# Two-layer transformer with four gated sequence mixers and squared-ReLU feed-forward

A Trainium2 kernel in Tile, and a series of changes to it. Each change is traced through the code, then its result is given.

Each weight chunk of 1024 columns is loaded by a sync DMA into one of three `wr` buffers. Unless `chunk` is called with `split` False, ScalarE copies it to a float32r high part `wh`, and VectorE writes the rest, the weights minus `wh`, back into the same buffer. TensorE then accumulates three products per block in PSUM: high times high, low times high, and high times low. A `Dual` buffer has two tensors at one offset, float32 `raw.f` and float32r `raw[:]`, and in `chunk` every read uses the view that last wrote the bytes. Waits between engines and DMAs come from tracked accesses, and `layer` runs the mixers, the output projection and four feed-forward groups in program order.

## The inputs

The reference program's inputs, by name, type and shape:

~~~text
x: float32 [1, 512, 1024]
positions: int32 [1, 512]
norm_mix: float32 [2, 1024]
w_in: float32 [2, 1024, 10032]
b_gate: float32 [2, 4096]
nsa_cmp_pos_k: float32 [2, 32, 64]
nsa_cmp_pos_v: float32 [2, 32, 64]
nsa_cmp_wk1: float32 [2, 2048, 256]
nsa_cmp_wk2: float32 [2, 256, 64]
nsa_cmp_wv1: float32 [2, 2048, 256]
nsa_cmp_wv2: float32 [2, 256, 64]
gla_w_alpha: float32 [2, 16, 256]
gla_b_alpha: float32 [2, 256]
gla_norm: float32 [2, 128]
fox_b_f: float32 [2, 8]
w_branch: float32 [2, 4, 512, 1024]
w_out: float32 [2, 1024, 1024]
norm_ff: float32 [2, 1024]
w_ff1: float32 [2, 1024, 4096]
w_ff2: float32 [2, 4096, 1024]
norm_final: float32 [1024]
~~~

## The kernel

This version passes the check below. Parts that the changes do not touch are left out, as marked.

~~~python
import sys
import numpy as np
import concourse.bass as bass
import concourse.tile as tile
from concourse import mybir
F32 = mybir.dt.float32
F32R = mybir.dt.float32r
I32 = mybir.dt.int32
BF16 = mybir.dt.bfloat16
AF = mybir.ActivationFunctionType
OP = mybir.AluOpType
AX = mybir.AxisListType.X
PSUM = bass.MemoryType.PSUM
DRAM = bass.MemoryType.DRAM
P = 128
S = 512
D = 1024
KT = 8
EPS = 1e-6
NEG = -1.0e30
MAGIC = 12582912.0
TWO_PI_A = 6.28125
TWO_PI_B = 0.001934051513671875
TWO_PI_C = 1.2556659646e-06
HPI = 1.5707963267948966
PI = 3.1415925
LN_SET = "natural_log_exp_and_others"
C_GMIX, C_GFF, C_BG, C_BA, C_GN, C_BF, C_PEK, C_PEV = 0, 8, 16, 48, 50, 51, 52, 68
C_GF = 84
NSMALL = 92
K_ID, K_INV, K_NI, K_ONE = 0, 128, 129, 137
K_U, K_MC, K_MF, K_B2 = 0, 128, 256, 384
NCONST = 137 + 128
GLA_LEVELS = (64, 32, 16, 8, 4, 2)
def fb(ap):
    return ap.bitcast(F32)
class Dual:
    def __init__(self, f, r):
        self._f, self._r, self.live = f, r, True
    @property
    def f(self):
        assert self.live
        return self._f
    def __getitem__(self, i):
        assert self.live
        return self._r[i]
class Kern:
    def __init__(self, tc, A, out, depth, dbg=None):
        self.tc, self.nc, self.A, self.out, self.depth = tc, tc.nc, A, out, depth
        self.dbg = dbg or {}
        self.pools = []
        self.trace = None
        self.cidx = 0
    TAGS = dict(wh=(2, 1024), yh=(5, 512), gt=(2, 512), v2=(4, 512), v3=(4, 768), A=(5, 512), Q1=(3, 512),
                Q2=(2, 512), m=(2, 512), r=(3, 512), p=(4, 512), sh=(3, 512), sm=(5, 64), sx=(6, 16), ng=(4,
                32), bc=(6, 1), rb=(1, 512), rt=(1, 4), hid=(1, 256), qk=(3, 512), G=(2, 512))
    def t(self, tag, cols=512, dt=F32, parts=P):
        bufs, mx = self.TAGS[tag]
        assert cols <= mx
        self.n = getattr(self, "n", 0) + 1
        return self.sb.tile([parts, cols], dt, name=f"{tag}_{self.n}", tag=tag, bufs=bufs)
    DUAL = dict(wr=(3, 1024), yl=(6, 512), e=(6, 512))
    def duals(self):
        nc = self.nc
        total = sum(n * c * 4 for n, c in self.DUAL.values())
        base = (nc.sbuf_base + 31) // 32 * 32
        self.arena = nc.alloc_sbuf_tensor("arena", [P, total // 4], F32)
        self.ring = {}
        for tag, (n, c) in self.DUAL.items():
            bufs = []
            for i in range(n):
                f = nc.alloc_sbuf_tensor_at(f"{tag}{i}f", [P, c], F32, offset=base)
                r = nc.alloc_sbuf_tensor_at(f"{tag}{i}r", [P, c], F32R, offset=base)
                bufs.append([f, r, None])
                base += c * 4
            self.ring[tag] = [0, bufs]
    def tr(self, tag):
        return self.dual(tag) if tag in self.DUAL else self.t(tag, 512, F32R)
    def dual(self, tag):
        r = self.ring[tag]
        b = r[1][r[0] % len(r[1])]
        r[0] += 1
        if b[2] is not None:
            b[2].live = False
        b[2] = Dual(b[0], b[1])
        return b[2]
    def ps(self, tag, cols=512):
        self.n = getattr(self, "n", 0) + 1
        return self.pp.tile([P, cols], F32, name=f"p{tag}_{self.n}", tag="ps" + tag,
                            bufs=self.BANKS[tag])
    def const(self, name, shape, dt=F32):
        return self.cp.tile(shape, dt, name=name, bufs=1)
    def mm(self, o, l, r, start, stop=True):
        i = self.nc.tensor.matmul(o, l, r, start=start, stop=stop, skip_group_check=True)
        if self.trace is not None:
            f = sys._getframe(1)
            b = f.f_back
            self.trace[i.ins.name] = f"{f.f_code.co_name}:{f.f_lineno}<{b.f_code.co_name}:{b.f_lineno} c{self.cidx}"
    def debug(self, name, ap, part=None):
        if name in self.dbg:
            dst = self.dbg[name]
            self.nc.sync.dma_start(dst if part is None else dst[part], ap)
    BANKS = dict(d=2, s=6)
    HI = 2000
    def hi(self):
        return self.tc.high_priority(self.HI)
    def build(self):
        tc = self.tc
        self.duals()
        with tc.tile_pool(name="cp", bufs=1) as cp, tc.tile_pool(name="sb", bufs=1) as sb, \
                tc.tile_pool(name="pp", bufs=1, space=PSUM) as pp, \
                tc.tile_pool(name="dr", bufs=1, space=DRAM) as dr:
            self.cp, self.sb, self.pp, self.dr = cp, sb, pp, dr
            self.xs = dr.tile([P, KT, S], F32, name="xs")
# ... lines 115 to 122 left out
    def load_x(self, src):
        x = []
        for k in range(KT):
            xk = self.sb.tile([P, S], F32, name=f"x{k}", tag=f"mx{k}", bufs=1)
            self.nc.sync.dma_start(xk[:], src[:, k, :])
            x.append(xk)
        return x
    def load_small(self, l):
        self.small = self.sb.tile([P, NSMALL], F32, name="small", tag="small", bufs=1)
        self.nc.sync.dma_start(self.small[:], self.A["small"][l])
# ... lines 133 to 145 left out
    def setup_more(self):
# ... lines 147 to 171 left out
        for i in range(4):
            b = self.const(f"B{i}", [P, S], F32R)
            nc.gpsimd.memset(fb(b[:]), 0.0)
            if i < 2:
                nc.gpsimd.memset(fb(b[64:96, :]), -1.0)
            else:
                nc.gpsimd.memset(fb(b[96:128, :]), -1.0)
            self.B.append(b)
        self.KC, self.VC = [], []
        for i in range(2):
            v = self.const(f"VC{i}", [P, P])
            k = self.const(f"KC{i}", [P, 192])
            nc.gpsimd.memset(v[:], 0.0)
            nc.gpsimd.memset(k[:], 0.0)
            self.VC.append(v)
            self.KC.append(k)
        posi = self.t("m", S, I32)
        nc.sync.dma_start(posi[:], A["pos"][0:1, :].to_broadcast([P, S]))
        ang = self.t("p")
        nc.vector.tensor_copy(ang[:], posi[:])
        nc.vector.tensor_scalar(ang[:], ang[:], cst[:, K_INV:K_INV + 1], None, OP.mult)
        n = self.t("p")
        nc.vector.tensor_scalar(n[:], ang[:], 1.0 / (2 * np.pi), MAGIC, OP.mult, OP.add)
        nc.vector.tensor_scalar(n[:], n[:], -MAGIC, None, OP.add)
        for c in (TWO_PI_A, TWO_PI_B, TWO_PI_C):
            nc.vector.scalar_tensor_tensor(ang[:], n[:], -c, ang[:], OP.mult, OP.add)
        nc.vector.tensor_scalar(ang[:], ang[:], -PI, PI, OP.max, OP.min)
        self.Sn = self.const("Sn", [P, S])
        self.Cn = self.const("Cn", [P, S])
        nc.scalar.activation(self.Sn[:], ang[:], AF.Sin)
        nc.scalar.activation(n[:], ang[:], AF.Abs)
        nc.vector.tensor_scalar(n[:], n[:], -1.0, HPI, OP.mult, OP.add)
        last = nc.scalar.activation(self.Cn[:], n[:], AF.Sin)
        self.Sc = self.const("Sc", [P, 32])
        self.Cc = self.const("Cc", [P, 32])
        for d, s in ((self.Sc, self.Sn), (self.Cc, self.Cn)):
            nc.vector.memset(d[:], 0.0)
            nc.vector.tensor_copy(d[:, 0:31], s[:, 31:S:16])
        self.back_to_exp(last)
    def back_to_exp(self, last):
        with self.tc.high_priority():
            ld = self.nc.scalar.preload_act_table_set(LN_SET)
        self.order(last, ld)
    def order(self, a, b):
        self.tc.add_manual_dep(b.ins, a.ins.name,
                               mybir.DependencyInfo(mybir.DependencyClass.NoSync, mybir.DependencyReason.DATA),
                               reason="table order")
    def sp(self, l, c, n=1, rows=slice(0, P)):
        return self.small[rows, c:c + n]
    def chunk(self, split=True):
        nc = self.nc
        i = self.cidx
        self.cidx += 1
        with self.tc.high_priority(4000 if i == 0 else 2000):
            raw = self.dual("wr")
            nc.sync.dma_start(raw.f[:], self.A["w"][i])
            if not split:
                return raw.f[:]
            wh = self.t("wh", 1024, F32R)
            nc.scalar.activation(wh[:], raw.f[:], AF.Copy)
            nc.vector.tensor_sub(raw[:], raw.f[:], fb(wh[:]))
        return wh, raw
    def mtile(self, xh, xl):
        wh, wl = self.chunk()
        o = self.ps(self.dtag)
        n = len(xh)
        for k in range(n):
            s = slice(k * P, (k + 1) * P)
            self.mm(o[:], wh[:, s], xh[k][:], k == 0, False)
            self.mm(o[:], wl[:, s], xh[k][:], False, False)
            self.mm(o[:], wh[:, s], xl[k][:], False, k == n - 1)
        return o
    def mhalves(self, xh, xl):
        wh, wl = self.chunk()
        for h in range(2):
            t = slice(h * 256, h * 256 + 256)
            o = self.ps(self.dtag, 256)
            for k in range(KT):
                s = slice(k * P, (k + 1) * P)
                self.mm(o[:], wh[:, s], xh[k][:, t], k == 0, False)
                self.mm(o[:], wl[:, s], xh[k][:, t], False, False)
                self.mm(o[:], wh[:, s], xl[k][:, t], False, k == KT - 1)
            yield o, t
    def vproducts(self, bank):
        acc = [self.ps(bank) for _ in range(2)]
        for half in range(2):
            wh, wl = self.chunk()
            for k in range(4):
                for t in range(4):
                    o = acc[t // 2][:, (t % 2) * 256:(t % 2) * 256 + 256]
                    kk = half * 4 + k
                    s = slice(k * 256, (k + 1) * 256)
                    ts = slice(t * P, (t + 1) * P)
                    self.mm(o, self.hh[kk][:, ts], wh[:, s], kk == 0 and t % 2 == 0, False)
                    self.mm(o, self.hl[kk][:, ts], wh[:, s], False, False)
                    self.mm(o, self.hh[kk][:, ts], wl[:, s], False, kk == 7)
        return acc
    def vtiles(self, evac, acc=None):
        acc = acc or self.vproducts("d")
        with self.hi():
            for t in range(4):
                evac(t, acc[t // 2][:, (t % 2) * 256:(t % 2) * 256 + 256])
    def rms(self, x, bank, early, in_psum=False):
        nc = self.nc
        acc = self.t("m")
        add = nc.vector.tensor_add if early else nc.gpsimd.tensor_add
        for k in range(KT):
            if k == 0:
                nc.scalar.activation(acc[:], x[k][:], AF.Square)
            else:
                sq = self.t("p")
                nc.scalar.activation(sq[:], x[k][:], AF.Square)
                add(acc[:], acc[:], sq[:])
        ss = self.ps(bank)
        for t in range(4):
            self.mm(ss[:, t:t + 1], acc[:, t * P:(t + 1) * P], self.ones[:, 0:1], t == 0)
        r = self.t("rt", 4)
        nc.vector.tensor_scalar(r[:], ss[:, 0:4], 1.0 / D, EPS, OP.mult, OP.add)
        nc.gpsimd.tensor_tensor(r[:], r[:], self.mhalf[:], OP.pow)
        dg = self.t("m")
        nc.vector.tensor_tensor(dg[:].rearrange("p (a b) -> p a b", a=4),
                                self.ident.unsqueeze(1).to_broadcast([P, 4, P]),
                                r[:].unsqueeze(2).to_broadcast([P, 4, P]), OP.mult)
        pb = self.ps(bank)
        self.mm(pb[:], self.ones, dg[:], True)
        if in_psum:
            return pb, r
        rb = self.t("rb")
        nc.scalar.activation(rb[:], pb[:], AF.Copy)
        return rb, r
    def hsplit(self, k):
        hh = self.sb.tile([P, S], F32R, name=f"hh{k}", tag=f"hh{k}", bufs=1)
        hl = self.sb.tile([P, S], F32R, name=f"hl{k}", tag=f"hl{k}", bufs=1)
        return hh, hl
    def norm_split(self, x, gcol):
        nc = self.nc
        HH, HL = [], []
        for k in range(KT):
            hh, hl = self.hsplit(k)
            g = gcol[:, k:k + 1]
            nc.scalar.activation(hh[:], x[k][:], AF.Copy, scale=g)
            nc.vector.scalar_tensor_tensor(hl[:], x[k][:], g, fb(hh[:]), OP.mult, OP.subtract)
            HH.append(hh)
            HL.append(hl)
        return HH, HL
    def scaled(self, dst, o, scale=1.0):
        with self.hi():
            self.nc.vector.scalar_tensor_tensor(dst, o, scale, self.rb[0:o.shape[0], :], OP.mult, OP.mult)
    def final(self, x):
        nc = self.nc
        g = self.sp(self.l, C_GF, 8)
        acc = self.t("m")
        for k in range(KT - 1):
            sq = acc if k == 0 else self.t("p")
            nc.scalar.activation(sq[:], x[k][:], AF.Square)
            if k > 0:
                nc.vector.tensor_add(acc[:], acc[:], sq[:])
            nc.scalar.activation(x[k][:], x[k][:], AF.Copy, scale=g[:, k:k + 1])
        k = KT - 1
        for h in range(2):
            H = slice(h * 256, h * 256 + 256)
            with self.hi():
# ... lines 334 to 337 left out
                for t in range(2):
                    self.mm(ss[:, 256 + t:257 + t], sq[:, t * P:(t + 1) * P], self.ones[:, 0:1], t == 0)
                nc.scalar.activation(x[k][:, H], x[k][:, H], AF.Copy, scale=g[:, k:k + 1])
                r = self.t("rt", 2)
                nc.vector.tensor_scalar(r[:], ss[:, 256:258], 1.0 / D, EPS, OP.mult, OP.add)
                nc.gpsimd.tensor_tensor(r[:], r[:], self.mhalf[:, 0:2], OP.pow)
                dg = self.t("r", 256)
                nc.vector.tensor_tensor(dg[:].rearrange("p (a b) -> p a b", a=2),
                                        self.ident.unsqueeze(1).to_broadcast([P, 2, P]),
                                        r[:].unsqueeze(2).to_broadcast([P, 2, P]), OP.mult)
                rb = ss[:, 0:256]
                self.mm(rb, self.ones, dg[:], True)
            for k2 in range(4):
                o = self.t("p")
# ... lines 352 to 354 left out
    def layer(self, l, x):
# ... lines 356 to 373 left out
        self.y, self.Ab, self.st, self.cd, self.gg, self.V = {}, [None] * 4, {}, {}, {}, {}
        gens = {}
        for it in MIXERS:
            f = getattr(self, it[0])
            if it[0] in STEPS:
                g = gens.get(it[:-1])
                if g is None:
                    g = gens[it[:-1]] = f(*it[1:-1])
                next(g, None)
            else:
                f(*it[1:])
        assert all(next(g, self) is self for g in gens.values())
        self.dtag = "s"
        rtags = ["yh"] * 5 + ["yl"] * 6 + ["e"] * 5
        rtags2 = ["v3"] * 4 + ["v2"] * 4 + ["A"] * 5 + ["sh"] * 3
        HH, HL = [], []
        for k in range(KT):
            hh, hl = self.tr(rtags2[k]), self.tr(rtags2[k + 8])
            nc.scalar.activation(hh[:], self.mixed[k][:], AF.Copy)
            nc.vector.tensor_sub(hl[:], self.mixed[k][:], fb(hh[:]))
            HH.append(hh)
            HL.append(hl)
        x = self.load_x(self.A["x"] if l == 0 else self.xs)
        for m in range(KT):
            o = self.mtile(HH, HL)
            nc.vector.tensor_add(x[m][:], x[m][:], o[:])
        self.hh, self.hl = self.norm_split(x, self.sp(l, C_GFF, 8))
        self.rb, self.rt = self.rms(x, "d", False)
        for g in range(4):
            tags = rtags if g % 2 == 0 else rtags2
            RH, RL = [], []
            for m in range(8):
                o = self.mtile(self.hh, self.hl)
                r = self.t("p")
                with self.hi():
                    nc.vector.scalar_tensor_tensor(r[:], o[:], 0.0, self.rb[:], OP.max, OP.mult)
                nc.scalar.activation(r[:], r[:], AF.Square)
                rh, rl = self.tr(tags[2 * m]), self.tr(tags[2 * m + 1])
                nc.scalar.activation(rh[:], r[:], AF.Copy)
                nc.vector.tensor_sub(rl[:], r[:], fb(rh[:]))
                RH.append(rh)
                RL.append(rl)
            for m in range(KT):
                last = l == self.depth - 1 and g == 3 and m == KT - 1
                for o, h in self.mhalves(RH, RL) if last else ((self.mtile(RH, RL), slice(0, S)),):
                    nc.vector.tensor_add(x[m][:, h], x[m][:, h], o[:])
        return x
    def ysplit(self, y):
        nc = self.nc
        yh = self.t("yh", 512, F32R)
        nc.scalar.activation(yh[:], y.f[:], AF.Copy)
        nc.vector.tensor_sub(y[:], y.f[:], fb(yh[:]))
        return yh, y
    def sigmoid(self, z):
        nc = self.nc
        nc.scalar.activation(z, z, AF.Exp, scale=-1.0)
        nc.scalar.activation(z, z, AF.Ln, bias=1.0)
        nc.scalar.activation(z, z, AF.Exp, scale=-1.0)
    def branch(self, n, qt):
        nc = self.nc
        yh, yl = [a for a, _ in self.y[n]], [b for _, b in self.y[n]]
        if qt == 0:
            for i in range(4):
                self.debug(f"y{n}", fb(yh[i][:]), i)
        if self.mixed is None:
            self.mixed = [self.sb.tile([P, S], F32, name=f"mixed{k}", tag=f"mx{k}", bufs=1) for k in range(KT)]
        gt = []
        for i in range(2):
            m = qt * 2 + i
            o = self.mtile(self.hh, self.hl)
            g = self.t("gt")
            self.scaled(g[:], o[:])
            nc.vector.tensor_scalar(g[:], g[:], self.sp(self.l, C_BG + n * 8 + m), -44.0, OP.add, OP.max)
            self.sigmoid(g[:])
            gt.append(g)
        wh, wl = self.chunk()
        new = qt not in self.begun
        self.begun.add(qt)
        for j in range(2):
            m = qt * 2 + j
            o = self.ps("d")
            for k in range(4):
                s = slice(k * 256 + j * P, k * 256 + j * P + P)
                self.mm(o[:], wh[:, s], yh[k][:], k == 0, False)
                self.mm(o[:], wl[:, s], yh[k][:], False, False)
                self.mm(o[:], wh[:, s], yl[k][:], False, k == 3)
            g = gt[j][:]
            with self.hi():
                nc.vector.tensor_mul(self.mixed[m][:] if new else g, o[:], g)
            if not new:
                nc.gpsimd.tensor_add(self.mixed[m][:], self.mixed[m][:], g)
    def qk_pair(self, b_tiles=None):
        nc = self.nc
# ... lines 467 to 470 left out
        for b in range(2):
            rr, ro = slice(b * 64, b * 64 + 64), slice(64 - b * 64, 128 - b * 64)
            A, Q1, Q2 = (self.t(x, 512, F32R) for x in ("A", "Q1", "Q2"))
            self.kstack(k32[rr, :], A, None if b_tiles is None else b_tiles[b], b)
            nc.scalar.activation(Q1[rr, :], q32[rr, :], AF.Copy)
            nc.vector.tensor_copy(Q1[ro, :], q32[rr, :])
            d = rr if b_tiles is None else slice(0, 64)
            nc.vector.tensor_sub(Q2[d, :], q32[rr, :], fb(Q1[rr, :]))
            out.append((A, Q1, Q2))
        return out
    def kstack(self, k, A, B, b):
        nc = self.nc
        rr, ro = slice(b * 64, b * 64 + 64), slice(64 - b * 64, 128 - b * 64)
        nc.scalar.activation(A[rr, :], k, AF.Copy)
        nc.vector.tensor_sub(A[ro, :], k, fb(A[rr, :]))
        if B is not None:
            nc.vector.tensor_copy(B[0:64, :], k)
    def regions(self, S3, win):
        w0 = 384 if win else 512
        return [(S3[0][:, 0:w0], 0), (S3[1][:, 0:384], P), (S3[2][:, 0:256], 256), (S3[2][:, 256:512], 256)]
    def pass1(self, A, Q1, win=False):
        S3 = [self.ps("s") for _ in range(3)]
        for j, (o, q0) in enumerate(self.regions(S3, win)):
            self.mm(o, A[:, j * P:(j + 1) * P], Q1[:, q0:q0 + o.shape[1]], j < 3)
        return S3
    def pass2(self, S3, B, Q2, kr, win=False):
        for j, (o, q0) in enumerate(self.regions(S3, win)):
            self.mm(o, B[kr, j * P:(j + 1) * P], Q2[kr, q0:q0 + o.shape[1]], False)
    def rowmax(self, S3, dst, win, negc=None):
        nc = self.nc
        M = self.t("m")
        dg = [S3[0][:, 0:P], S3[1][:, 0:P], S3[2][:, 0:P], S3[2][:, 384:512]]
        for j in range(4):
# ... lines 504 to 506 left out
            else:
                nc.vector.scalar_tensor_tensor(ms, dg[j], negc[j], self.maskc, OP.add, OP.add)
        if win:
            F = self.t("r", 256)
# ... lines 511 to 516 left out
        for j, (o, q0) in enumerate(offs):
# ... lines 518 to 520 left out
            else:
                nc.vector.scalar_tensor_tensor(ms, o, negc[j], ms, OP.add, OP.max)
        R = self.t("sx", 16)
        nc.vector.tensor_reduce(R[:], M[:].rearrange("p (a b) -> p a b", b=32), axis=AX, op=OP.max, apply_transpose=True)
        R4 = self.t("sm", 64, parts=32)
        r4 = R4[:].rearrange("p (a b) -> p a b", b=4)
        for i in range(4):
            nc.gpsimd.tensor_copy(r4[:, :, i], R[32 * i:32 * i + 32, :])
        m = self.t("sx", 16, parts=32)
        nc.vector.tensor_reduce(m[:], r4, axis=AX, op=OP.max)
# ... lines 531 to 533 left out
    def probs(self, S3, win=False, bias=None, strict=False):
# ... lines 535 to 540 left out
        for j, (s, q0, tl) in enumerate(srcs):
# ... lines 542 to 544 left out
            nc.scalar.activation(d, s, AF.Exp, **kw)
            nc.gpsimd.affine_select(d[:, 0:P], d[:, 0:P], [[1, P]], OP.is_gt if strict else OP.is_ge, 0.0,
                                    base=0, channel_multiplier=-1)
            if win and j < 2:
                nc.gpsimd.affine_select(d[:, 256:384], d[:, 256:384], [[-1, P]], OP.is_gt, 0.0,
                                        base=0, channel_multiplier=1)
            out.append((d, q0))
        return out
    def pv(self, o, V, pr, start=True):
        for j, (p, q0) in enumerate(pr):
            self.mm(o[:, q0:q0 + p.shape[1]], V[j], p, j == 0 and start)
    def recip(self, s, rows):
        nc = self.nc
        r = self.t("r")
        nc.scalar.activation(r[rows, :], s, AF.Ln)
        nc.scalar.activation(r[rows, :], r[rows, :], AF.Exp, scale=-1.0)
        return r
    def v_plain(self, tag, c):
        if c == 0:
            self.V[tag] = [self.t(tag, 512) for _ in range(4)]
        V, nc = self.V[tag], self.nc
        self.vtiles(lambda t, o: nc.scalar.activation(V[t][:, c * 256:c * 256 + 256], o, AF.Copy,
                                                      scale=self.rt[:, t:t + 1]))
    def sb_v(self, c, acc):
        nc = self.nc
        if c == 0:
            self.vsb = {}
        def ev(t, o):
            v = self.sb.tile([P, S], F32R, name=f"vs{t}{c}", tag=f"mx{2 * t + c}", bufs=1)
            v4 = v[:].rearrange("p (h b) -> p h b", h=4)
            o4 = o.rearrange("p (h b) -> p h b", h=4)
            r = self.rt[:, t:t + 1]
            nc.scalar.activation(v4[:, :, 0:64], o4, AF.Copy, scale=r)
            nc.vector.scalar_tensor_tensor(v4[:, :, 64:128], o4, r, fb(v4[:, :, 0:64]), OP.mult, OP.subtract)
            self.vsb[t, c] = v
        self.vtiles(ev, acc)
    def sb_qk(self, i):
        self.st[1, i] = self.qk_pair()
    def sb_att(self, i):
        nc, st = self.nc, self.st[1, i]
        y = self.dual("yl")
        W = (512, 512, 256)
        for b in range(2):
# ... lines 588 to 591 left out
            E = [self.dual("e") for _ in range(3)]
# ... lines 593 to 599 left out
            F = [e.f for e in E]
            for n in range(3):
                e, s = F[n][:, 0:W[n]], S3[n][:, 0:W[n]]
                nc.scalar.activation(e, s, AF.Abs)
                nc.scalar.activation(e, e, AF.Exp, scale=-1.0)
                nc.scalar.activation(e, e, AF.Ln, bias=1.0)
                nc.vector.scalar_tensor_tensor(e, s, 0.0, e, OP.max, OP.add)
            yield
            def strict():
                for q in (3, 2, 0, 1):
                    d = at(F, q)[:, q * P:(q + 1) * P]
                    nc.gpsimd.affine_select(d, d, [[-1, P]], OP.is_gt, 0.0, base=0, channel_multiplier=1)
            strict()
            for q in (3, 2, 0, 1):
                c = at(F, q)[:, ::-1]
                nc.vector.tensor_tensor_scan(c, self.ones[:, 0:1].to_broadcast([P, (q + 1) * P]), c, 0.0, OP.mult, OP.add)
            for n in range(3):
                e = F[n][:, 0:W[n]]
# ... lines 618 to 627 left out
            H = []
            for n in range(3):
                hh = self.t("sh", 512, F32R)
                nc.scalar.activation(hh[:, 0:W[n]], S3[n][:, 0:W[n]], AF.Copy)
                nc.vector.tensor_sub(E[n][:, 0:W[n]], S3[n][:, 0:W[n]], fb(hh[:, 0:W[n]]))
                H.append(hh)
            yield
# ... lines 635 to 640 left out
            r = self.t("r")
            nc.scalar.activation(r[rr, :], o[64:128, :], AF.Copy)
            nc.vector.tensor_add(y.f[rr, :], o[0:64, :], r[rr, :])
            if b == 0:
                yield
        self.y.setdefault(1, []).append(self.ysplit(y))
    def vpair_evac(self, V, pair0):
        nc = self.nc
        def ev(t, o):
            v = V[t][:, pair0 * 192:(pair0 + 2) * 192].rearrange("p (a b) -> p a b", b=192)
            s = o.rearrange("p (a b) -> p a b", b=128)
            nc.scalar.activation(v[:, :, 0:64], s[:, :, 0:64], AF.Copy, scale=self.rt[:, t:t + 1])
            nc.scalar.activation(v[:, :, 128:192], s[:, :, 64:128], AF.Copy, scale=self.rt[:, t:t + 1])
            nc.gpsimd.memset(v[:, :, 64:128], 1.0)
        return ev
    def fox_v(self, c):
        if c == 0:
            self.vfox = [self.t("v3", 768) for _ in range(4)]
        self.vtiles(self.vpair_evac(self.vfox, 2 * c))
    def small_proj(self):
        nc = self.nc
        o = self.mtile(self.hh, self.hl)
        self.smallp = self.sb.tile([P, S], F32, name="smallp", tag="smallp", bufs=1)
        self.scaled(self.smallp[:], o[:])
        R = slice(64, 72)
        z = self.smallp[R, :]
        nc.vector.tensor_scalar(z, z, self.sp(self.l, C_BF, 1, R), None, OP.add)
        e = self.t("m")
        self.logsig(z, e[R, :])
        c = self.t("m")
        nc.vector.tensor_tensor_scan(c[R, :], self.ones[R, 0:1].to_broadcast([8, S]), e[R, :], 0.0, OP.mult, OP.add)
        pc = self.ps("s")
        for j in range(4):
# ... lines 674 to 679 left out
        self.gd = self.dr.tile([24, S], F32, name="gd", tag="gd", bufs=2)
        nc.sync.dma_start(self.gd[:], g)
    def fox_qk(self, i):
        self.st[3, i] = self.qk_pair(self.B)
    def fox(self, i):
# ... lines 685 to 702 left out
        self.y.setdefault(3, []).append(self.ysplit(y))
    def rope(self, o, scale, r=None):
        nc = self.nc
        x = self.t("qk")
        r = x if r is None else r
        self.scaled(x[:], o[:], scale)
        s = self.t("qk")
        nc.vector.stream_shuffle(s[:], x[:], list(range(8, 16)) + list(range(0, 8)) + list(range(16, 32)))
        nc.gpsimd.tensor_mul(s[:], s[:], self.Sn[:])
        nc.vector.tensor_mul(r[:], x[:], self.Cn[:])
        nc.vector.tensor_add(r[:], r[:], s[:])
        return r
    def compress_in(self, pecol):
# ... lines 716 to 719 left out
        for hf in range(2):
# ... lines 721 to 726 left out
            for g in range(2):
                nc.gpsimd.tensor_copy(d[:, :, g * 32 + 31], self.sp(self.l, pecol + hf * 8, 8))
            out.append(d)
        return out
    def cmp_in(self, i):
        if i == 0:
            self.load_wsm(0)
            self.hid = self.t("hid", 256)
        self.cd[i] = self.compress_in((C_PEK, C_PEV)[i])
    def cmp_step(self, i, c):
        nc, d = self.nc, self.cd[i]
        w = self.chunk(False).rearrange("p (l m) -> p l m", l=4)
        o = self.ps("d", 128)
        hv = o[:].rearrange("p (t c) -> p t c", t=2)
# ... lines 741 to 750 left out
        if c == 3:
            for t in range(2):
                ht = self.hid[:, i * 128 + t * 64:i * 128 + t * 64 + 64]
                bc = self.t("bc", 1)
                nc.vector.tensor_copy(bc[:], ht[:, 31:32])
                nc.vector.tensor_scalar(ht, ht, bc[:], None, OP.add)
    def load_wsm(self, i):
        self.wsm = self.sb.tile([P, 256], F32, name=f"wsm{i}", tag="wsm", bufs=1)
        self.nc.sync.dma_start(self.wsm[:], self.A["wsm"][self.l, i])
    def nsa_k(self, i):
        kr = self.rope(self.mtile(self.hh, self.hl), 1.0)
        for g in range(2):
            A = self.t("A", 512, F32R)
            self.kstack(kr[g * 64:g * 64 + 64, :], A, self.B[2 * i + g], g)
            self.Ab[2 * i + g] = A
    def nsa_v(self):
        self.vnsa = [self.t("v2", 512) for _ in range(4)]
        self.vtiles(self.vpair_evac(self.vnsa, 0))
    def nsa_q(self, i):
        if i == 0:
            self.q, self.yn = [], [None] * 4
        self.q.append(self.rope(self.mtile(self.hh, self.hl), 0.125, self.dual("e").f))
    def cmp_out(self):
        nc, hid = self.nc, self.hid
        u = self.t("m", 256)
        nc.scalar.activation(u[:], hid[:], AF.Square)
        nc.vector.tensor_scalar(u[:], u[:], 0.044715, 1.0, OP.mult, OP.add)
        nc.vector.tensor_mul(u[:], u[:], hid[:])
        nc.vector.tensor_scalar(u[:], u[:], 1.5957691216057308, -44.0, OP.mult, OP.max)
# ... lines 780 to 788 left out
        kx = self.t("sm", 64)
        nc.scalar.activation(kx[:], kp[:], AF.Copy)
        ksh = self.t("sm", 64)
        nc.vector.stream_shuffle(ksh[:], kx[:], list(range(8, 16)) + list(range(0, 8)) + list(range(16, 32)))
# ... lines 793 to 798 left out
        for t in range(2):
            for g in range(2):
                nc.gpsimd.tensor_copy(hr5[:, t, g], g4[:, 1, t, g * 32:g * 32 + 32].unsqueeze(1).to_broadcast([P, 4, 32]))
        for g in range(2):
            K = self.KC[g]
# ... lines 804 to 812 left out
    def gate_rows(self, pi, br):
        gb = self.t("G")
        for b in range(2):
            r = (2 * pi + b) * 3 + br
            self.nc.sync.dma_start(gb[b * 64:b * 64 + 64, :], self.gd[r:r + 1, :].to_broadcast([64, S]))
        return gb
    def nsa(self, pi):
        nc = self.nc
        g, q, Ab, V = pi // 2, self.q, self.Ab, self.vnsa
        if True:
            G = [self.gate_rows(pi, 1 + br) for br in range(2)]
            add = self.yn[pi] is not None
            y = self.yn[pi] = self.yn[pi] or self.dual("yl")
            for b in range(2):
# ... lines 827 to 829 left out
                Q1, Q2 = self.t("Q1", 512, F32R), self.t("Q2", 512, F32R)
                nc.scalar.activation(Q1[rr, :], qx, AF.Copy)
                nc.vector.tensor_copy(Q1[ro, :], qx)
                nc.vector.tensor_sub(Q2[0:64, :], qx, fb(Q1[rr, :]))
                for br in range(2):
                    win = br == 1
# ... lines 836 to 843 left out
                    r = self.recip(o[slice(64 - g * 64, 128 - g * 64), :], rr)
                    nc.gpsimd.tensor_mul(r[rr, :], r[rr, :], G[br][rr, :])
                    if br == 0 and not add:
                        nc.vector.tensor_mul(y.f[rr, :], o[od, :], r[rr, :])
                    else:
                        nc.vector.tensor_mul(r[rr, :], o[od, :], r[rr, :])
                        nc.gpsimd.tensor_add(y.f[rr, :], y.f[rr, :], r[rr, :])
                    if not (b and br):
                        yield
        if add:
            self.nsa_done(pi)
    def nsa_done(self, pi):
        self.y.setdefault(0, [None] * 4)[pi] = self.ysplit(self.yn[pi])
    def nsa_cmp(self, g):
        nc, q = self.nc, self.q
        sc = self.ps("s")
        self.mm(sc[:], self.KC[g][:, 64:192], q[2 * g][:], True, False)
        self.mm(sc[:], self.KC[g][:, 0:128], q[2 * g + 1][:], False, True)
        T = self.t("m")
        nc.vector.transpose(T[:], sc[:])
        T3 = T[:].rearrange("p (a b) -> p a b", b=32)
        nc.vector.scalar_tensor_tensor(T[:], self.cmpno[:], NEG, T[:], OP.mult, OP.add)
        mx = self.t("sx", 16)
        nc.vector.tensor_reduce(mx[:], T3, axis=AX, op=OP.max)
# ... lines 868 to 870 left out
        sm = self.t("sx", 16)
        nc.vector.tensor_reduce(sm[:], T3, axis=AX, op=OP.add)
        nc.vector.tensor_scalar(sm[:], sm[:], 0.5, None, OP.max)
        nc.vector.reciprocal(sm[:], sm[:])
# ... lines 875 to 877 left out
        for pi in (2 * g, 2 * g + 1):
            yield
            G = self.gate_rows(pi, 0)
            oc = self.ps("s")
            pr = slice(64 * (pi % 2), 64 * (pi % 2) + 64)
            self.mm(oc[:], self.VC[g][pr, :], Pc[pr, :], True)
            y = self.yn[pi]
            if y is None:
# ... lines 886 to 891 left out
    def gla_v(self, c):
        self.v_plain("v3", c)
        self.vgla = self.V["v3"]
    def gla_x(self, n, i):
        if n == 0 and i == 0:
            self.gq, self.gk, self.gb = [], [], []
        o = self.mtile(self.hh, self.hl)
        x = self.dual("e").f
        self.scaled(x[:], o[:], 1.0 if n else 0.125)
        (self.gk if n else self.gq).append(x)
    def gla_b(self, i):
        nc, l, b = self.nc, self.l, self.gb
        if i == 0:
            self.load_wsm(1)
        if True:
            o = self.ps("s")
            self.mm(o[:], self.wsm[32:48, i * P:(i + 1) * P], self.smallp[32:48, :], True)
            z = self.t("m")
            nc.vector.tensor_scalar(z[:], o[:], self.sp(l, C_BA + i), None, OP.add)
            self.logsig(z[:], z[:])
            nc.vector.tensor_scalar(z[:], z[:], 1.0 / 16.0, -80.0, OP.mult, OP.max)
# ... lines 913 to 915 left out
    def gla_gate(self, j):
        nc = self.nc
        o = self.mtile(self.hh, self.hl)
        g = self.t("sh")
        self.scaled(g[:], o[:])
        u = self.t("m")
        self.logsig(g[:], u[:])
        nc.scalar.activation(u[:], u[:], AF.Exp)
        nc.gpsimd.tensor_mul(g[:], g[:], u[:])
        self.gg[j] = g
    def gla(self, i):
# ... lines 927 to 930 left out
        if True:
            QZ = [self.t("G") for _ in range(2)]
# ... lines 933 to 937 left out
            F = self.t("sx", 16)
# ... lines 939 to 1058 left out
    def logsig(self, z, out):
        nc = self.nc
        e = self.t("r")
        r = e[z.start_partition():z.start_partition() + z.shape[0], :]
        nc.scalar.activation(r, z, AF.Abs)
        nc.scalar.activation(r, r, AF.Exp, scale=-1.0)
        nc.scalar.activation(r, r, AF.Ln, bias=1.0)
        nc.vector.scalar_tensor_tensor(out, z, 0.0, r, OP.min, OP.subtract)
def _kxm(w, c0):
    k = w.shape[0] // P
    return w[:, c0:c0 + P].reshape(k, P, P).transpose(1, 0, 2).reshape(P, k * P)
def _cols(w, cols):
    z = np.zeros((w.shape[0], P), w.dtype)
    for dst, src, n in cols:
        z[:, dst:dst + n] = w[:, src:src + n]
    return z
STEPS = dict(sb_att=8, fox=4, nsa=8, nsa_cmp=3, gla=11)
MIXERS = [tuple(int(a) if a.isdigit() else a for a in w.split(".")) for w in """
# ... lines 1077 to 1096 left out
    def vt(cols, halves=(0, 1)):
        for half in halves:
            out.append(w[half * 512:(half + 1) * 512][:, cols].reshape(4, P, 256).transpose(1, 0, 2).reshape(P, 1024))
# ... lines 1100 to 1103 left out
    def branch(n, qt):
        for i in range(2):
            mt(5936 + n * 1024 + (qt * 2 + i) * P)
        c = qt * 256
        out.append(inp["w_branch"][l][n][:, c:c + 256].reshape(4, P, 256).transpose(1, 0, 2).reshape(P, 1024))
    def qk(q0, k0, i):
        mt(q0 + i * P)
        mt(k0 + i * P)
# ... lines 1112 to 1133 left out
def constants():
# ... lines 1135 to 1152 left out
    for li, h in enumerate(GLA_LEVELS):
# ... lines 1154 to 1156 left out
        else:
            g[:, 64 + (li - 1) * 256:64 + li * 256] = np.tile(mk, (1, 4))
    return c, c2, g, cmp
def host_arrays(inp, depth):
# ... lines 1161 to 1184 left out
    f["rmask"] = np.tile((np.arange(S) % 64 != 0).astype(np.int32), (P, 1))
    return f
DEPTH = 2
def kernel(**inputs):
# ... lines 1189 to 1192 left out
    A = {k: nc.dram_tensor(f"in_{k}", v.shape, mybir.dt.from_np(v.dtype), kind="ExternalInput").ap()
         for k, v in arrays.items()}
    out = nc.dram_tensor("out_y", (P, KT, S), F32, kind="ExternalOutput").ap()
# ... lines 1196 to 1201 left out
~~~

## The check

Each version is built for the chip and then run in the instruction-level simulator with its race detector on. The run must end, and the outputs must be finite and agree with the reference within bounds. A version can fail by a data race (a PSUM bank conflict among them), a semaphore race, a deadlock, NaN or inf, wrong values, a read of memory that it has not written, or a refusal by the build. The simulator fills memory that was never written with NaN and refuses most reads of bytes that still belong to an earlier tile. Tile gives a tile its slot at its first write; tiles of one tag take their slots in the order in which the code first writes them, while other ready work may be reordered; a deadlock over slots is found when the kernel is built.

## Change 1, to the kernel above

~~~diff
--- before.py
+++ after.py
@@ -50,6 +50,7 @@
         self.dbg = dbg or {}
         self.pools = []
         self.trace = None
+        self.dma_low = False
         self.cidx = 0
     TAGS = dict(wh=(2, 1024), yh=(5, 512), gt=(2, 512), v2=(4, 512), v3=(4, 768), A=(5, 512), Q1=(3, 512),
                 Q2=(2, 512), m=(2, 512), r=(3, 512), p=(4, 512), sh=(3, 512), sm=(5, 64), sx=(6, 16), ng=(4,
@@ -218,7 +219,7 @@
                                reason="table order")
     def sp(self, l, c, n=1, rows=slice(0, P)):
         return self.small[rows, c:c + n]
-    def chunk(self, split=True):
+    def chunk(self, split=True, dma_low=False):
         nc = self.nc
         i = self.cidx
         self.cidx += 1
@@ -229,10 +230,14 @@
                 return raw.f[:]
             wh = self.t("wh", 1024, F32R)
             nc.scalar.activation(wh[:], raw.f[:], AF.Copy)
-            nc.vector.tensor_sub(raw[:], raw.f[:], fb(wh[:]))
+            if dma_low:
+                nc.scalar.activation(raw[:], fb(wh[:]), AF.Copy, scale=-1.0)
+                nc.gpsimd.dma_start(raw[:], self.A["w"][i].bitcast(F32R), accum_op=OP.add)
+            else:
+                nc.vector.tensor_sub(raw[:], raw.f[:], fb(wh[:]))
         return wh, raw
     def mtile(self, xh, xl):
-        wh, wl = self.chunk()
+        wh, wl = self.chunk(dma_low=self.dma_low)
         o = self.ps(self.dtag)
         n = len(xh)
         for k in range(n):
@@ -413,10 +418,12 @@
                 nc.vector.tensor_sub(rl[:], r[:], fb(rh[:]))
                 RH.append(rh)
                 RL.append(rl)
+            self.dma_low = True
             for m in range(KT):
                 last = l == self.depth - 1 and g == 3 and m == KT - 1
                 for o, h in self.mhalves(RH, RL) if last else ((self.mtile(RH, RL), slice(0, S)),):
                     nc.vector.tensor_add(x[m][:, h], x[m][:, h], o[:])
+            self.dma_low = False
         return x
     def ysplit(self, y):
         nc = self.nc
~~~

The change adds a `dma_low` flag under which `mtile`, in the last loop of `layer`, gets its low weight part from a negated copy of `wh` and an accumulating DMA of `A["w"][i]` into `raw`. Two things are to be checked: whether the build accepts the accumulating DMA between the float32r views, and whether the matmuls on `wl` read `raw` only after that DMA has landed.

`chunk` first runs `nc.sync.dma_start(raw.f[:], self.A["w"][i])`, so this source already fits the buffer in shape and element size. The new DMA names source and destination as float32r, 4 bytes per element, and each destination element once. It is issued from `nc.gpsimd`; the Trainium skill, "DMA: Bandwidth & Descriptors", ties accumulation, and the cast that a float32r destination implies, to that path. The rules for such a DMA are met. Its accumulate also reads the destination, through `raw[:]`, the view that the negated copy has just written.

On `raw[:]` the accesses are: ScalarE writes `-wh`, the DMA reads and rewrites it, the matmuls read `wl[:, s]`. All three use one float32r tensor, so each depends on the one before, and TensorE waits for the DMA's full count of 16. The copy into `wh` reads `raw.f` before the negated copy overwrites it, since the latter needs `wh`. The sum left in `raw` is the weights minus `wh`.

Verdict: it passes the check.

Result: the version passed the check.

## Change 2, on top of change 1

~~~diff
--- before.py
+++ after.py
@@ -232,7 +232,7 @@
             nc.scalar.activation(wh[:], raw.f[:], AF.Copy)
             if dma_low:
                 nc.scalar.activation(raw[:], fb(wh[:]), AF.Copy, scale=-1.0)
-                nc.gpsimd.dma_start(raw[:], self.A["w"][i].bitcast(F32R), accum_op=OP.add)
+                nc.gpsimd.dma_start(raw.f[:], self.A["w"][i], accum_op=OP.add)
             else:
                 nc.vector.tensor_sub(raw[:], raw.f[:], fb(wh[:]))
         return wh, raw
@@ -247,7 +247,7 @@
             self.mm(o[:], wh[:, s], xl[k][:], False, k == n - 1)
         return o
     def mhalves(self, xh, xl):
-        wh, wl = self.chunk()
+        wh, wl = self.chunk(dma_low=self.dma_low)
         for h in range(2):
             t = slice(h * 256, h * 256 + 256)
             o = self.ps(self.dtag, 256)
~~~

The change issues the accumulating DMA through the float32 view `raw.f` with an uncast source, and passes `dma_low` from `mhalves` as well. Two things are to be checked: whether the write through `raw.f` is ordered between the negated copy into `raw[:]` and the matmuls on `wl`, and whether the build accepts a float32 DMA as the last writer of a float32r matmul operand.

`duals` allocates the two views of a buffer as separate tensors at one `offset=base`. Under `dma_low`, `nc.scalar.activation(raw[:], fb(wh[:]), AF.Copy, scale=-1.0)` writes all 4096 bytes per partition through the float32r tensor, so they now belong to it. The next access is `nc.gpsimd.dma_start(raw.f[:], self.A["w"][i], accum_op=OP.add)`. The Trainium skill, "DMA: Bandwidth & Descriptors", states that an accumulate reads its destination and writes it later. That read goes through `raw.f`, over bytes owned by `raw[:]`. Ordering the DMA after the copy does not change the owner, so the simulator refuses the read, in the first `mtile` with the flag set.

At the second place both sides of the DMA are float32 and it comes from `nc.gpsimd`, as accumulation requires. The matmuls on `wl` would then read `raw[:]`, but the DMA precedes them and is met first. On a chip both names are the same addresses; what the read breaks is the simulator's ownership rule.

Verdict: it reads memory that it has not written, or goes out of bounds.

Result: the version read memory that it had not written, or went out of bounds.

~~~text
RuntimeError: Attempt to read data for sbuf tensor wr2f_59 (id: 11) accessed memory that's potentially conflicting with
  - wr2r_60 (line 74, 
~~~

## Change 3, on top of change 1

This one passes the check and is taken as given; later changes start from it.

~~~diff
--- before.py
+++ after.py
@@ -232,7 +232,7 @@
             nc.scalar.activation(wh[:], raw.f[:], AF.Copy)
             if dma_low:
                 nc.scalar.activation(raw[:], fb(wh[:]), AF.Copy, scale=-1.0)
-                nc.gpsimd.dma_start(raw[:], self.A["w"][i].bitcast(F32R), accum_op=OP.add)
+                nc.gpsimd.dma_start(raw.f[:], self.A["w"][i], accum_op=OP.add)
             else:
                 nc.vector.tensor_sub(raw[:], raw.f[:], fb(wh[:]))
         return wh, raw
@@ -247,7 +247,7 @@
             self.mm(o[:], wh[:, s], xl[k][:], False, k == n - 1)
         return o
     def mhalves(self, xh, xl):
-        wh, wl = self.chunk()
+        wh, wl = self.chunk(dma_low=self.dma_low)
         for h in range(2):
             t = slice(h * 256, h * 256 + 256)
             o = self.ps(self.dtag, 256)
@@ -418,7 +418,6 @@
                 nc.vector.tensor_sub(rl[:], r[:], fb(rh[:]))
                 RH.append(rh)
                 RL.append(rl)
-            self.dma_low = True
             for m in range(KT):
                 last = l == self.depth - 1 and g == 3 and m == KT - 1
                 for o, h in self.mhalves(RH, RL) if last else ((self.mtile(RH, RL), slice(0, S)),):
~~~

## Change 4, on top of change 3

~~~diff
--- before.py
+++ after.py
@@ -231,7 +231,7 @@
             wh = self.t("wh", 1024, F32R)
             nc.scalar.activation(wh[:], raw.f[:], AF.Copy)
             if dma_low:
-                nc.scalar.activation(raw[:], fb(wh[:]), AF.Copy, scale=-1.0)
+                nc.scalar.activation(raw.f[:], fb(wh[:]), AF.Copy, scale=-1.0)
                 nc.gpsimd.dma_start(raw.f[:], self.A["w"][i], accum_op=OP.add)
             else:
                 nc.vector.tensor_sub(raw[:], raw.f[:], fb(wh[:]))
@@ -418,6 +418,7 @@
                 nc.vector.tensor_sub(rl[:], r[:], fb(rh[:]))
                 RH.append(rh)
                 RL.append(rl)
+            self.dma_low = True
             for m in range(KT):
                 last = l == self.depth - 1 and g == 3 and m == KT - 1
                 for o, h in self.mhalves(RH, RL) if last else ((self.mtile(RH, RL), slice(0, S)),):
~~~

The change writes the negated copy of `wh` through the float32 view `raw.f`, and sets `self.dma_low` to True again before the last loop of `layer`. Two things are to be checked: whether the build accepts `raw` as a float32r matmul operand when its writers use `raw.f`, and whether the matmuls on `wl` wait for the accumulating DMA issued through `raw.f`.

`wl` is the `Dual` that `chunk` returns, and `wl[:, s]` goes through `__getitem__` to `self._r[i]`, a tensor allocated as F32R. The operand handed to `matmul` here therefore keeps its float32r dtype, and its type by itself gives the build no reason to refuse.

With the flag True, the sync load, the negated copy and the accumulating DMA all write `raw.f`. The accumulate's read of its destination is also through `raw.f`, just written there, so that step holds. After it all 4096 bytes per partition belong to the float32 tensor, and in this turn of the buffer nothing in `chunk` has written `raw[:]`. In `mtile` the first matmul reads `wh`, a tile of its own. The second, `self.mm(o[:], wl[:, s], xh[k][:], False, False)`, reads the float32r tensor over bytes owned by `raw.f`. Waiting for the DMA's full count does not alter that owner, so the simulator refuses the read. On a chip both names are the same addresses.

Verdict: it reads memory that it has not written, or goes out of bounds.

Result: the version read memory that it had not written, or went out of bounds.

~~~text
RuntimeError: Attempt to read data for sbuf tensor wr2r_60 (id: 12) accessed memory that's potentially conflicting with
  - wr2f_59 (line 73, 
~~~
